# A change to a kernel

A Trainium2 kernel in raw Bass. Each change is traced through the code before it is run; then its result is given, and at the end why.

## The inputs

From the reference program:

~~~python
D_MODEL = 1024
BATCH = 1
SEQ = 256
DEPTH = 1
DEC_BATCH = 1
DEC_SEQ = 64
PAST_LEN = 512
CHUNK = 64
Q_BLOCK = 128
FOX_HD = 64
FOX_HEADS = (D_MODEL // 2) // FOX_HD
FOX_W = FOX_HEADS * FOX_HD
DIFF_HD = 64
DIFF_HEADS = (D_MODEL // 2) // (2 * DIFF_HD)
DIFF_W = DIFF_HEADS * 2 * DIFF_HD
MIX_WIDTH = FOX_W + DIFF_W
OFF_FQ = 0
OFF_FK = OFF_FQ + FOX_W
OFF_FV = OFF_FK + FOX_W
OFF_FF = OFF_FV + FOX_W
OFF_DQ = OFF_FF + FOX_HEADS
OFF_DK = OFF_DQ + DIFF_W
OFF_DV = OFF_DK + DIFF_W
IN_COLS = OFF_DV + DIFF_W
NUM_BUCKETS = 32
MAX_DISTANCE = 128
N_EXPERTS = 32
TOP_K = 4
D_FF = D_MODEL
SWIGLU_LIMIT = 7.0
SWIGLU_ALPHA = 1.702
PLE_DIM = 256
NORM_EPS = 1e-6
SUBLN_EPS = 1e-5
NEG_INF = -1e30
FORGET_BIAS_INIT = 2.0
kernel_name = "fox_diff_hybrid_moe_stream_step"
_drawn_inputs = setup_inputs
def setup_inputs(seed: int = 0) -> dict:
    key = jax.random.key(seed)
    ks = iter(jax.random.split(key, 40))
    f32 = jnp.float32
    def nrm(shape, scale=1.0):
        return jax.random.normal(next(ks), shape, f32) * scale
    inp = {}
    inp["x_prompt"] = nrm((BATCH, SEQ, D_MODEL))
    inp["x_sample"] = nrm((DEC_BATCH, DEC_SEQ, D_MODEL))
    inp["p_prompt"] = nrm((DEPTH, BATCH, SEQ, PLE_DIM))
    inp["p_sample"] = nrm((DEPTH, DEC_BATCH, DEC_SEQ, PLE_DIM))
    inp["cache_fox_k"] = nrm((DEPTH, DEC_BATCH, PAST_LEN, FOX_HEADS, FOX_HD))
    inp["cache_fox_v"] = nrm((DEPTH, DEC_BATCH, PAST_LEN, FOX_HEADS, FOX_HD))
    inp["cache_fox_logf"] = jax.nn.log_sigmoid(FORGET_BIAS_INIT + nrm((DEPTH, DEC_BATCH, PAST_LEN, FOX_HEADS)))
    inp["cache_diff_k"] = nrm((DEPTH, DEC_BATCH, PAST_LEN, DIFF_HEADS, 2, DIFF_HD))
    inp["cache_diff_v"] = nrm((DEPTH, DEC_BATCH, PAST_LEN, DIFF_HEADS, 2 * DIFF_HD))
    inp["g_mix"] = 1.0 + nrm((DEPTH, D_MODEL), 0.02)
    inp["w_in"] = nrm((DEPTH, D_MODEL, IN_COLS), D_MODEL ** -0.5)
    inp["b_forget"] = FORGET_BIAS_INIT + nrm((DEPTH, FOX_HEADS), 0.1)
    inp["diff_lambda"] = nrm((DEPTH, 4, DIFF_HD), 0.1)
    inp["diff_subln_g"] = 1.0 + nrm((DEPTH, 2 * DIFF_HD), 0.02)
    inp["rel_bias_table"] = nrm((NUM_BUCKETS, DIFF_HEADS), 0.1)
    inp["w_o"] = nrm((DEPTH, MIX_WIDTH, D_MODEL), MIX_WIDTH ** -0.5)
    inp["g_ffn"] = 1.0 + nrm((DEPTH, D_MODEL), 0.02)
    inp["w_router"] = nrm((DEPTH, D_MODEL, N_EXPERTS), D_MODEL ** -0.5)
    inp["b_router"] = nrm((DEPTH, N_EXPERTS), 0.01)
    inp["w_gate"] = nrm((DEPTH, N_EXPERTS, D_MODEL, D_FF), D_MODEL ** -0.5)
    inp["b_gate"] = nrm((DEPTH, N_EXPERTS, D_FF), 0.01)
    inp["w_up"] = nrm((DEPTH, N_EXPERTS, D_MODEL, D_FF), D_MODEL ** -0.5)
    inp["b_up"] = nrm((DEPTH, N_EXPERTS, D_FF), 0.01)
    inp["w_down"] = nrm((DEPTH, N_EXPERTS, D_FF, D_MODEL), D_FF ** -0.5)
    inp["b_down"] = nrm((DEPTH, N_EXPERTS, D_MODEL), 0.01)
    inp["g_ple"] = 1.0 + nrm((DEPTH, D_MODEL), 0.02)
    inp["w_ple_gate"] = nrm((DEPTH, D_MODEL, D_MODEL), D_MODEL ** -0.5)
    inp["w_ple_proj"] = nrm((DEPTH, PLE_DIM, D_MODEL), PLE_DIM ** -0.5)
    inp["g_final"] = 1.0 + nrm((D_MODEL,), 0.02)
    return inp
def setup_inputs(seed=0):
    import zlib
    import numpy as np
    out = dict(_drawn_inputs(seed))
    spreads = {}
    factors = {'b_gate': 8.0, 'b_up': 8.0, 'b_down': 8.0, 'g_ple': 44.966, 'g_final': 7.454}
    for name, (base, spread) in spreads.items():
        noise = np.random.default_rng([zlib.crc32(name.encode()), seed]).standard_normal(out[name].shape)
        drawn = base * np.exp(spread * noise) if base else spread * noise
        out[name] = jnp.asarray(drawn.astype(out[name].dtype))
    for name, factor in factors.items():
        out[name] = (out[name] * factor).astype(out[name].dtype)
    return out
~~~

## The kernel

This version passes the check below. Parts that the changes do not touch are left out, as marked.

~~~python
# ... lines 1 to 4 stand in the diff
from concourse import mybir
F32 = mybir.dt.float32
I32 = mybir.dt.int32
U32 = mybir.dt.uint32
ALU = mybir.AluOpType
ACT = mybir.ActivationFunctionType
AXX = mybir.AxisListType.X
P = 128
D = 1024
DC = D // P
SEQ, DEC, PAST = 256, 64, 512
NTOK = SEQ + DEC
ROWS = [128, 128, 64]
COL = [64, 192, 0]
NT = 3
FH, HD = 8, 64
DH = 4
GW = 512
# ... lines 23 to 27 left out
EPS, SUB_EPS = 1e-6, 1e-5
# ... lines 29 to 31 left out
KEYS = PAST + NTOK
SLOTS = 64
RUNS = NTOK // SLOTS
EXTRA = NTOK * TOPK // (SLOTS + 1) + 1
ITEMS = NE + EXTRA
COLS = ITEMS + 2
FAR = 4096
# ... lines 39 to 44 stand in the diff
BW = 640
def t5_ranges():
    nb, me = NB // 2, NB // 4
    rels = list(range(-(PAST + P - 1), P))
# ... lines 49 to 59 left out
def build(nc, A, O):
    ctx = ExitStack()
    with ctx:
        def sb(name, shape, dt=F32):
            return ctx.enter_context(nc.sbuf_tensor(name, shape, dt))
        def sem(name):
            return ctx.enter_context(nc.semaphore(name))
        ps = ctx.enter_context(nc.psum_tensor("ps", [P, 8, 512], F32))
        psf = ps[:, :, :].rearrange("p b n -> p (b n)")
        ring = sb("ring", [P, RING, DC * 512])
        early = sb("early", [P, 2, DC * 512])
        X = sb("X", [P, NT, D])
        H = sb("H", [P, NT, D])
        hT = sb("hT", [P, DC, NTOK])
        area = sb("area", [P, 9216])
        def piece(slot):
            return ring[:, slot, :].rearrange("p (c n) -> p c n", c=DC)
        qT = [area[:, x * 1280:(x + 1) * 1280].rearrange("p (m n) -> p m n", m=4) for x in range(2)]
        kT = [area[:, 2560 + x * 3328:2560 + (x + 1) * 3328].rearrange("p (m n) -> p m n", m=4) for x in range(2)]
        kcache = [ring[:, 5, x * 2048:(x + 1) * 2048].rearrange("p (t n) -> p t n", t=4) for x in range(2)]
        vnew = [ring[:, 5, x * 1536:(x + 1) * 1536].rearrange("p (t n) -> p t n", t=3) for x in range(2)]
        vcache = [early[:, 0, x * 2048:(x + 1) * 2048].rearrange("p (t n) -> p t n", t=4) for x in range(2)]
        relb = early[:, 1, 0:4 * BW].rearrange("p (h n) -> p h n", h=4)
        o = 4 * BW
        upto = early[:, 1, o:o + 576]
# ... lines 85 to 88 left out
        S = ring[:, 1, 0:4 * SW].rearrange("p (b n) -> p b n", b=4)
        PTs = ring[:, 2, 0:1408].rearrange("p (b n) -> p b n", b=2)
        logs = ring[:, 2, 1408:1408 + 2 * KEYS].rearrange("p (b n) -> p b n", b=2)
        krow = [ring[:, 0, x * 1536:(x + 1) * 1536].rearrange("p (t n) -> p t n", t=3) for x in range(2)]
        CT = ring[0:FH, 5, 3072:3072 + KEYS]
# ... lines 94 to 125 left out
        ident = sb("ident", [P, P])
        below = sb("below", [P, P])
        ones = sb("ones", [P, P])
# ... lines 129 to 134 left out
        subg = sb("subg", [P, P])
        z = sb("z", [P, 4, NT * FH])
        LF = sb("LF", [P, NT, FH])
        LC = sb("LC", [P, 4, FH])
        cq = sb("cq", [P, NT, FH])
# ... lines 140 to 142 left out
        ssd = sb("ssd", [P, NT, DH])
        mx = sb("mx", [P, 16, NT])
        rs = sb("rs", [P, 16, NT])
# ... lines 146 to 155 left out
        rowi = sb("rowi", [P, 1], U32)
        far = sb("far", [P, 1])
# ... lines 158 to 165 stand in the diff
        pT = ring[:, 2, 2048:2688].rearrange("p (c n) -> p c n", c=2)
        prow = ring[:, 3, 0:768].rearrange("p (t n) -> p t n", t=NT)
        gfin = ring[:, 3, 768:1792]
        tsig = ring[:, 3, 1792:2816]
        Yg = [v.rearrange("p (k n) -> p k n", n=D) for v in (ring[:, 4, :], ring[:, 5, :], area[:, 0:TOPK * D])]
        yscr = nc.dram_tensor("expert_rows", [NTOK * TOPK * 2, GW], F32, kind="Internal").ap()
        cscr = nc.dram_tensor("running_logs", [FH, KEYS], F32, kind="Internal").ap()
        rvec = nc.dram_tensor("rel_vector", [DH, 768], F32, kind="Internal").ap()
# ... lines 174 to 182 stand in the diff
        gT_ps, gT_sb = sem("gT_ps"), sem("gT_sb")
        hT_ps, hT_sb = sem("hT_ps"), sem("hT_sb")
        kc_ps, kc_sb = sem("kc_ps"), sem("kc_sb")
        ff_ps, zabs, lse, lf_ok = sem("ff_ps"), sem("zabs"), sem("lse"), sem("lf_ok")
        ct_ps, ct_sb = sem("ct_ps"), sem("ct_sb")
        u_ps, u_sb = sem("u_ps"), sem("u_sb")
        kr_ps, kr_sb = sem("kr_ps"), sem("kr_sb")
        s_ps, s_sb, exp_ok, prob_ok = sem("s_ps"), sem("s_sb"), sem("exp_ok"), sem("prob_ok")
        pt_ps, pt_sb, o_ps, o_sb = sem("pt_ps"), sem("pt_sb"), sem("o_ps"), sem("o_sb")
        sub_ss, sub_rstd, mixed_ok = sem("sub_ss"), sem("sub_rstd"), sem("mixed_ok")
# ... lines 193 to 196 left out
        items_ok, scatter_turn = sem("items_ok"), sem("scatter_turn")
        wst = [sem(f"wst{i}") for i in range(RING)]
        piece_used = sem("piece_used")
        pick_ok, sel_ok, rows_ps, rows_sb, rownum_ok = [sem(n) for n in ("pick_ok", "sel_ok", "rows_ps", "rows_sb", "rownum_ok")]
        tokT_ps, tok_ok, actT_ps, actT_ok = [sem(n) for n in ("tokT_ps", "tok_ok", "actT_ps", "actT_ok")]
        g_sb, sig_ok, up_sb, act_ok = sem("g_sb"), sem("sig_ok"), sem("up_sb"), sem("act_ok")
        y_sb, rowi_ok, y_dma, yrow_free = sem("y_sb"), sem("rowi_ok"), sem("y_dma"), sem("yrow_free")
        pair_ok, need_ok, rank_ps, table_ps = sem("pair_ok"), sem("need_ok"), sem("rank_ps"), sem("table_ps")
        tail_in = [sem(f"tail_in{i}") for i in range(3)]
# ... lines 206 to 223 stand in the diff
        wexp = [A[n][0].rearrange("e (h p c) n -> e h p c n", h=2, c=QC) for n in ("w_gate", "w_up", "w_down")]
        UNITS = [(1, u // 2, u % 2) for u in range(8)] + [(0, h // 2, h % 2) for h in range(8)]
# ... lines 226 to 233 stand in the diff
        def item(i, d=0):
            return (i[0], i[1] + d)
# ... lines 236 to 241 left out
        def down(tile, n):
            return tile[n * SLOTS:(n + 1) * SLOTS, :]
        @block.sync
        def _(sp):
            sp.dma_start(X[:, 0:2, :], A["x_prompt"][0].rearrange("(t p) n -> p t n", p=P)).then_inc(x_in, 16)
            sp.dma_start(X[0:DEC, 2, :], A["x_sample"][0]).then_inc(x_in, 16)
            for x, n in enumerate(("cache_fox_k", "cache_diff_k")):
# ... lines 249 to 284 stand in the diff
            sp.wait_ge(o_ps, NO)
            for s in (1, 2, 5):
                load(0, s)
            for r, nm in enumerate(("b_gate", "b_up", "b_down")):
# ... lines 289 to 316 left out
        def _(pool):
            g = nc.gpsimd
            n = 0
            def link(ins):
                nonlocal n
                n += 1
                ins.then_inc(pool_seq, 1)
                pool.wait_ge(pool_seq, n)
# ... lines 325 to 338 left out
            def power(tile, width, scale, eps, src_sem, src_n, dst_sem):
                pool.wait_ge(src_sem, src_n)
                link(g.tensor_scalar(tile, tile, scale, eps, ALU.mult, ALU.add))
                g.tensor_tensor(tile, tile, half[0:tile.shape[0], 0:width], ALU.pow).then_inc(dst_sem, 1)
# ... lines 343 to 347 left out
            link(g.memset(zvec, 0.0))
            link(g.memset(bvec, 0.0))
            pool.wait_ge(tab_in, 16)
            ranges, first = t5_ranges()
# ... lines 352 to 362 stand in the diff
                g.dma_start(O[nm + "_s"][0, 0], vnew[x][0:DEC, 2, :]).then_inc(out_dma, 16)
            pool.wait_ge(kr_sb, 16)
# ... lines 365 to 373 stand in the diff
            g.iota(tok4[:, :], [[TOPK * P, NT]], base=TOPK - FAR, channel_multiplier=TOPK, allow_small_or_imprecise_dtypes=True)
            link(g.iota(iota_x, [[1, EXTRA]], base=0, channel_multiplier=0, allow_small_or_imprecise_dtypes=True))
# ... lines 376 to 407 left out
        def _(act_e):
            s = nc.scalar
            n = 0
            def link(ins):
                nonlocal n
                n += 1
                ins.then_inc(act_seq, 1)
                act_e.wait_ge(act_seq, n)
# ... lines 416 to 431 left out
            s.dma_start(subg[:, :], A["diff_subln_g"].to_broadcast([P, P])).then_inc(small_in, 16)
            s.dma_start(br[:, :], A["b_router"].to_broadcast([P, NE])).then_inc(small_in, 16)
            s.dma_start(gE[:, :, :], A["g_ffn"][0].rearrange("(h p c) -> p h c", h=2, c=QC)).then_inc(small_in, 16)
            s.dma_start(wr[:, :, :], A["w_router"][0].rearrange("(c p) n -> p c n", p=P)).then_inc(small_in, 16)
            act_e.wait_ge(gT_sb, 1)
            evac_T(0, 0)
            act_e.wait_ge(zabs, 1)
            act_e.wait_ge(consts, 2)
# ... lines 440 to 459 stand in the diff
            def evac_PT(i):
                act_e.wait_ge(pt_ps, i + 1)
                if i >= 2:
                    act_e.wait_ge(o_ps, i - 1)
                s.activation(PTs[:, i % 2, 0:384], ps[:, 4, 0:384], ACT.Copy)
                s.activation(PTs[:, i % 2, 384:640], ps[:, 5, 0:256], ACT.Copy)
                s.activation(PTs[0:64, i % 2, 640:704], ps[0:64, 5, 256:320], ACT.Copy).then_inc(pt_sb, 1)
            def evac_O(i):
                act_e.wait_ge(o_ps, i + 1)
                w, c0 = (P, GW + i * P) if i < DH else (HD, (i - DH) * HD)
# ... lines 470 to 493 stand in the diff
            for t in range(NT):
                act_e.wait_ge(x1_ok, 2 * (t + 1))
                squares(1, t)
            for t in range(NT):
                r = ROWS[t]
                act_e.wait_ge(top_ok, t + 1)
                s.activation(w4[0:r, t, :], top[0:r, t, 0:TOPK], ACT.Exp, bias=wsum[0:r, 0, t:t + 1],
                             accum_out=wsum[0:r, 1, t:t + 1]).then_inc(w_exp, 1)
            def token_rows(i):
                act_e.wait_ge(rows_ps, lin(i, 1, 1))
                s.activation(tok_rows, ps[:, ROWS_BANK, :], ACT.Copy).then_inc(rows_sb, 1)
# ... lines 505 to 516 stand in the diff
            n1 = act_e.value_load(cnti[0:1, 0:1], min_val=NE - 1, max_val=ITEMS - 1)
            with act_e.Fori(0, n1) as j:
                trip((j, 1))
            act_e.wait_ge(pT_ps, 1)
            s.activation(pT, psf[:, 0:1024].rearrange("p (c n) -> p c n", c=2)[:, :, 0:NTOK], ACT.Copy).then_inc(pT_sb, 1)
            for t in range(NT):
                r = ROWS[t]
                act_e.wait_ge(pj_ps, t + 1)
# ... lines 525 to 548 left out
        def _(pe):
            T = nc.tensor
            def mm(out, lhsT, rhs, first, last):
                return T.matmul(out, lhsT, rhs, start=first, stop=last)
# ... lines 553 to 572 left out
            pe.wait_ge(kc_sb, 7)
# ... lines 574 to 578 left out
            def cumsums():
                pe.wait_ge(lf_ok, 1)
# ... lines 581 to 628 stand in the diff
                    key0 = {0: PAST + DEC, 1: PAST + DEC, 2: 0}[t]
                    cuts = [lo] + ([512] if lo < 512 < hi else []) + [hi]
                    for a0, a1 in zip(cuts, cuts[1:]):
# ... lines 632 to 640 stand in the diff
                    pe.wait_ge(pt_sb, i)
                B = S[:, OUTS[i][0] % 4, :]
                for j in range(3):
                    T.transpose(ps[:, 4, j * P:(j + 1) * P], B[:, j * P:(j + 1) * P], ident[:, :])
                for j in range(4):
                    T.transpose(ps[:, 5, j * DEC:(j + 1) * DEC], B[0:DEC, 384 + j * P:384 + (j + 1) * P], ident[0:DEC, 0:DEC])
                T.transpose(ps[0:DEC, 5, 4 * DEC:5 * DEC], B[0:DEC, 896:960], ident[0:DEC, 0:DEC]).then_inc(pt_ps, 1)
# ... lines 648 to 656 stand in the diff
                mm(ps[:, b, P:P + w], PT[:, 2 * P:3 * P], vnew[x][:, 1, c0:c0 + w], False, True)
                for j in range(4):
                    mm(ps[0:DEC, b, 2 * P:2 * P + w], PT[:, 384 + j * DEC:384 + (j + 1) * DEC], vcache[x][:, j, c0:c0 + w], j == 0, False)
# ... lines 660 to 706 stand in the diff
                r = ROWS[t]
                pe.wait_ge(rows_ok, NT + t + 1)
# ... lines 709 to 713 left out
            def logits(t):
                r = ROWS[t]
                pe.wait_ge(hn_sb, t + 1)
                pe.wait_ge(x1_ok, t + 1)
                for c in range(DC):
# ... lines 719 to 726 stand in the diff
            normed_to_T(0)
            project_out(1, 1)
# ... lines 729 to 745 left out
            def gather(i):
                pe.wait_ge(pick_ok, lin(i, 1, 1))
                for t in range(NT):
                    r = ROWS[t]
                    for n in range(2):
                        mm(down(ps[:, ROWS_BANK, :], n), pick[0:r, t, :], H[0:r, t, n * GW:(n + 1) * GW], t == 0, t == NT - 1)
                for t in range(NT):
                    r = ROWS[t]
                    for n in range(2):
                        last = mm(down(ps[:, NUM_BANK, 0:1], n), pick[0:r, t, :], slotc[0:r, t:t + 1], t == 0, t == NT - 1)
                last.then_inc(rows_ps, 1)
# ... lines 757 to 760 left out
            def tokens(i):
                pe.wait_ge(rows_sb, lin(i, 1, 1))
                columns_of(tok_rows, TOK_BANK).then_inc(tokT_ps, 1)
            def bias(r, b):
# ... lines 765 to 773 left out
            def trip(i):
# ... lines 775 to 779 left out
                bias(1, U_BANK)
                product(i, 2, tokT, U_BANK)
                product(i, 3, tokT, U_BANK)
# ... lines 783 to 795 stand in the diff
            mm(ps[0:1, TAB_BANK, 101:102], need, ones[:, 0:1], True, True).then_inc(rank_ps, 1)
            tokens(FIRST)
            pe.wait_ge(pair_ok, 1)
            mm(ps[0:1, TAB_BANK, 128:128 + EXTRA], eid, pairs, True, True)
            mm(ps[:, TAB_BANK, 160:160 + EXTRA], pair_of, pairs, True, True).then_inc(table_ps, 1)
# ... lines 801 to 845 left out
        def _(dve):
            V = nc.vector
            n = 0
            def link(ins):
                nonlocal n
                n += 1
                ins.then_inc(dve_seq, 1)
                dve.wait_ge(dve_seq, n)
# ... lines 854 to 873 left out
            V.scalar_tensor_tensor(z[:, 1, :], z[:, 0, :], -1.0, z[:, 0, :], ALU.mult, ALU.max).then_inc(zabs, 1)
            dve.wait_ge(lse, 1)
            V.scalar_tensor_tensor(LF[:, :, :].rearrange("p t h -> p (t h)"), z[:, 0, :], 0.0, z[:, 3, :], ALU.min, ALU.subtract).then_inc(lf_ok, 1)
            for i in range(2):
                ins = V.tensor_tensor(dlam[:, 128 * i:128 * i + 64], dlam[:, 128 * i:128 * i + 64], dlam[:, 128 * i + 64:128 * i + 128], ALU.mult)
# ... lines 879 to 888 stand in the diff
            link(V.tensor_scalar(subg[:, :], subg[:, :], 1.0 - LAMBDA_INIT, None, ALU.mult))
            dve.wait_ge(rel_in, 16)
            link(V.memset(relb[0:CHUNK, :, 576:640], NEG))
            def new_key_rows():
                for g8 in range(8):
# ... lines 894 to 901 stand in the diff
                if u >= 4:
                    dve.wait_ge(pt_ps, OUT_OF[u - 4] + 1)
                o = 512 * score_bank(u)
                h = u - 2 * DH
                if x == 0:
                    dve.wait_ge(logs_in[h % 2], 16 * (h // 2 + 1))
                for t in range(NT):
                    r = ROWS[t]
                    src, dst = psf[0:r, o + SC[t][0]:o + SC[t][1]], S[0:r, u % 4, SC[t][0]:SC[t][1]]
                    if x == 1:
                        ins = V.tensor_tensor(dst, src, relb[0:r, m, BC[t][0]:BC[t][1]], ALU.add)
                    else:
                        k0 = 0 if t == 2 else PAST + DEC
# ... lines 915 to 931 left out
            def weights(i):
                us = OUTS[i]
                dve.wait_ge(exp_ok, us[-1] + 1)
                for u in us:
                    for t in range(NT):
                        r = ROWS[t]
                        ins = V.reciprocal(ri[0:r, u, t:t + 1], rs[0:r, u, t:t + 1])
                if len(us) == 1:
                    ins.then_inc(prob_ok, 1)
                    return
                link(ins)
                for t in range(NT):
                    r = ROWS[t]
                    ins = V.scalar_tensor_tensor(cc[0:r, i, t:t + 1], rs[0:r, us[0], t:t + 1], lam[0:r, 1:2], ri[0:r, us[1], t:t + 1], ALU.mult, ALU.mult)
                link(ins)
                for t in range(NT):
                    r = ROWS[t]
# ... lines 949 to 977 stand in the diff
                src = ps[0:r, 2 * t + h, :] if t < 2 else down(ps[:, 4, :], h)
                V.tensor_tensor(X[0:r, t, h * GW:(h + 1) * GW], src, X[0:r, t, h * GW:(h + 1) * GW], ALU.add).then_inc(x1_ok, 1)
            def normed_T(t):
                r = ROWS[t]
                dve.wait_ge(hn_ps, t + 1)
                V.tensor_tensor(hT[:, :, COL[t]:COL[t] + r], psf[:, 6 * 512:8 * 512].rearrange("p (c n) -> p c n", n=P)[:, :, 0:r],
                                gT[:, 8:16].unsqueeze(2).to_broadcast([P, DC, r]), ALU.mult).then_inc(hn_sb, 1)
# ... lines 985 to 1143 left out
    arrays, ins, outs = {}, {}, {}
# ... lines 1145 to 1147 left out
        ins[name] = nc.dram_tensor("in_" + name, arr.shape, F32, kind="ExternalInput").ap()
    for name, shape in _OUTS:
        outs[name] = nc.dram_tensor("out_" + name, shape, F32, kind="ExternalOutput").ap()
# ... lines 1151 to 1159 left out
~~~

## The check

Each version is built for the chip and then run in the instruction-level simulator with its race detector on. The run must end, and the outputs must be finite and agree with the reference within bounds. A version can fail by a data race, a semaphore race, a deadlock, NaN or inf, wrong values, a read of memory that it has not written, or a refusal by the build. The simulator fills memory that was never written with NaN and refuses most reads of bytes that still belong to an earlier tile. The race detector takes semaphore waits and drains, with what follows from them, as order. Queue order serves between TensorE's matmuls and transposes, except in the row-tile case below; on another engine it does not order a compute instruction's write after an earlier compute instruction's read, whatever the distance. It also counts as data races, when nothing orders them, two engines on one PSUM bank and 32-partition quadrant, reads included; two matmuls from different row tiles of one tiling mode into one bank and quadrant; and two Pool instructions in which different Q7 cores both read or both write the same 16 partitions, the cores being counted from each operand's start partition. A wait on an engine's compute instruction covers its earlier compute instructions. Most reads of SBUF or PSUM bytes last written under another tensor's name are refused, padding included.

## Change 1, to the kernel above

~~~diff
--- before.py
+++ after.py
@@ -1,4 +1,5 @@
 from contextlib import ExitStack
+import itertools
 import math
 import numpy as np
 import concourse.bass as bass
@@ -39,6 +40,7 @@
 RING = 6
 PPI = 6
 QC = 4
+CHUNK_SLOTS = 8
 SC = [(0, 128), (128, 384), (384, 960)]
 SW = 960
 BC = [(512, 640), (384, 640), (0, 576)]
@@ -158,8 +160,12 @@
         gE = sb("gE", [P, 2, QC])
         itemtab = sb("itemtab", [1, COLS], I32)
         cnti = sb("cnti", [1, 1], I32)
-        bvec = area[0:DH, 0:768]
-        zvec = area[0:DH, 768:1536]
+        bvec = ring[0:DH, 2, 3072:3840]
+        zvec = ring[0:DH, 1, 0:768]
+        squares_of = ring[:, 2, 3072:4096].rearrange("p (t n) -> p t n", t=2)
+        chunks = ring[:, 3:5, :].rearrange("p b n -> p (b n)")
+        wv = piece(0)
+        wout = [piece(3), piece(4)]
         wple = early[:, :, :].rearrange("p b n -> p (b n)").rearrange("p (c n) -> p c n", c=DC)
         ple = ring[:, 0, 0:NT * D].rearrange("p (t n) -> p t n", t=NT)
         wproj = ring[:, 2, 0:2048].rearrange("p (c n) -> p c n", c=2)
@@ -174,9 +180,9 @@
         rscr = nc.dram_tensor("rel_by_distance", [DH, P, 769], F32, kind="Internal").ap()
         x_in, g_in, small_in, kc_in, vc_in, ff_in, tab_in = [sem(n) for n in ("x_in", "g_in", "small_in", "kc_in", "vc_in", "ff_in", "tab_in")]
         bias_in, rel_out, rel_rows, rel_in, out_dma = [sem(n) for n in ("bias_in", "rel_out", "rel_rows", "rel_in", "out_dma")]
-        wpre = [sem(f"wpre{i}") for i in range(8)]
+        wqk = [sem(f"wqk{i}") for i in range(CHUNK_SLOTS)]
+        wv_in, wout_in = sem("wv_in"), sem("wout_in")
         consts = sem("consts")
-        relvec = sem("relvec")
         logs_out, logs_in = sem("logs_out"), [sem("logs_in0"), sem("logs_in1")]
         dve_seq, act_seq, pool_seq = sem("dve_seq"), sem("act_seq"), sem("pool_seq")
         sumsq, rstd_ok, rows_ok = sem("sumsq"), sem("rstd_ok"), sem("rows_ok")
@@ -206,18 +212,32 @@
         yg = [sem(f"yg{i}") for i in range(NT)]
         x2_ok, pT_ps, pT_sb, pj_ps, pj_sb, gt_ps, tg_ok, x3_ok = [sem(n) for n in ("x2_ok", "pT_ps", "pT_sb", "pj_ps", "pj_sb", "gt_ps", "tg_ok", "x3_ok")]
         block = ctx.enter_context(nc.Block())
-        PRE_SLOT = [0, 1, 2, 3, 4, 0, 3, 4]
         OFF_D = OFF_FF + FH
-        PRE_COL = [OFF_D, OFF_D + GW, OFF_D + 2 * GW, 0, GW, 2 * GW]
-        GROUPS = [4, 8, 11, 15, 19, 22]
-        PRODUCTS = [(pc, m) for pc, kind in enumerate("qkvqkv") for m in range(3 if kind == "v" else 4)]
-        FILL = [1, 1, 2, 1, 2, 1, 2, 1]
-        FILLED = [GROUPS[2] + sum(FILL[:u]) for u in range(len(FILL) + 1)]
+        OFF = {(1, "q"): OFF_D, (1, "k"): OFF_D + GW, (1, "v"): OFF_D + 2 * GW, (0, "q"): 0, (0, "k"): GW, (0, "v"): 2 * GW}
+        PRODUCTS = [(1, "q", 0), (1, "k", 0),
+                    (1, "q", 1), (1, "k", 1), (1, "v", 0), (1, "v", 1), (1, "v", 2),
+                    (1, "q", 2), (1, "k", 2),
+                    (1, "q", 3), (1, "k", 3), (0, "v", 0),
+                    (0, "q", 0), (0, "k", 0), (0, "v", 1),
+                    (0, "v", 2), (0, "q", 1), (0, "k", 1),
+                    (0, "q", 2), (0, "k", 2),
+                    (0, "q", 3), (0, "k", 3)]
+        BEFORE, EARLY = 2, 7
+        FILL = [5, 2, 3, 3, 3, 2, 2, 0, 0]
+        FILLED = [BEFORE + sum(FILL[:p]) for p in range(len(FILL) + 1)]
         assert FILLED[-1] == len(PRODUCTS)
+        CHUNKS = [i for i, (x, kind, m) in enumerate(PRODUCTS) if kind != "v"]
         def product_bank(i):
-            return i % 6 if i < GROUPS[2] else 2 + i % 2
+            return (4, 7, 4, 7, 5, 6, 4)[i] if i < EARLY else 7
+        def bank_before(i):
+            return max([k for k in range(i) if product_bank(k) == product_bank(i)], default=None)
+        def chunk(k):
+            o = (k % CHUNK_SLOTS) * DC * P
+            return chunks[:, o:o + DC * P].rearrange("p (c n) -> p c n", c=DC)
+        def out_bank(i):
+            return 6 + (i % 2 if i >= 8 else 0)
         def score_bank(u):
-            return 2 * (u % 2) if u >= len(FILL) else 0
+            return 2 * (u % 2)
         OUT_PRE = 10 * 16
         w_in = A["w_in"][0].rearrange("(c p) n -> p c n", p=P)
         w_o = A["w_o"][0].rearrange("(c p) n -> p c n", p=P)
@@ -226,8 +246,9 @@
         OUTS = [(2 * i, 2 * i + 1) for i in range(DH)] + [(8 + h,) for h in range(FH)]
         OUT_OF = {u: i for i, us in enumerate(OUTS) for u in us}
         NU, NO = len(UNITS), len(OUTS)
-        def ends(u):
-            return OUT_OF[u] if 0 <= u < NU and OUTS[OUT_OF[u]][-1] == u else None
+        PAIRS = NU // 2
+        def outs_of(p):
+            return [i for i, us in enumerate(OUTS) if 0 <= p < PAIRS and us[0] // 2 == p]
         def lin(i, m, a=0):
             reg, c = i
             return c * m + a if reg is None else reg * m + (c * m + a)
@@ -249,36 +270,43 @@
                 sp.dma_start(kcache[x], A[n].rearrange(RE[n], p=P)).then_inc(kc_in, 16)
             sp.dma_start(wff[:, :, :], w_in[:, :, OFF_FF:OFF_FF + FH]).then_inc(ff_in, 16)
             sp.dma_start(LC[:, :, :], A["cache_fox_logf"][0, 0].rearrange("(t p) h -> p t h", p=P)).then_inc(ff_in, 16)
-            def load_pre(i):
-                src = w_in[:, :, PRE_COL[i]:PRE_COL[i] + GW] if i < 6 else w_o[:, :, (i - 6) * GW:(i - 5) * GW]
-                sp.dma_start(piece(PRE_SLOT[i]), src).then_inc(wpre[i], 16)
-            for i in range(5):
-                load_pre(i)
+            def load_chunk(k):
+                x, kind, m = PRODUCTS[CHUNKS[k]]
+                o = OFF[x, kind] + m * P
+                sp.dma_start(chunk(k), w_in[:, :, o:o + P]).then_inc(wqk[k % CHUNK_SLOTS], 16)
+            def load_values(x):
+                sp.dma_start(wv, w_in[:, :, OFF[x, "v"]:OFF[x, "v"] + GW]).then_inc(wv_in, 16)
+            for k in range(4):
+                load_chunk(k)
+            load_values(1)
+            for k in range(4, CHUNK_SLOTS):
+                load_chunk(k)
             for x, n in enumerate(("cache_fox_v", "cache_diff_v")):
                 sp.dma_start(vcache[x], A[n].rearrange(RE[n], p=P)).then_inc(vc_in, 16)
-            sp.wait_ge(relvec, 1)
-            sp.dma_start(rvec[:, :], bvec).then_inc(rel_out, 16)
-            sp.wait_ge(rel_out, 16)
-            rows = rvec.unsqueeze(0).to_broadcast([P, DH, 768])
-            sp.dma_start(rscr.rearrange("h p n -> p h n")[:, :, 0:768], rows).then_inc(rel_rows, 16)
-            sp.wait_ge(rel_rows, 16)
-            skew = bass.AP(rscr.tensor, P - 1, [[768, P], [769 * P, DH], [1, BW]])
-            sp.dma_start(relb, skew).then_inc(rel_in, 16)
-            for i in range(5, 8):
-                sp.wait_ge(u_ps, GROUPS[(0, 3, 4)[i - 5]])
-                load_pre(i)
             def load(e, s):
                 src = wexp[s // 2][bass.ds(e, 1), s % 2].rearrange("a p c n -> (a p) c n") if not isinstance(e, int) else wexp[s // 2][e, s % 2]
                 sp.dma_start(ring[:, s, :].rearrange("p (c n) -> p c n", c=QC), src).then_inc(wst[s], 16)
             def wait_used(i, s):
                 sp.wait_ge(piece_used, lin(i, PPI, s + 1))
+            def load_logs(h):
+                if h >= 2:
+                    sp.wait_ge(s_sb, 2 * DH + h - 1)
+                sp.dma_start(logs[:, h % 2, :], cscr[h:h + 1, :].to_broadcast([P, KEYS])).then_inc(logs_in[h % 2], 16)
             sp.wait_ge(ct_sb, 1)
             sp.dma_start(cscr[:, :], CT).then_inc(logs_out, 16)
             sp.wait_ge(logs_out, 16)
-            for h in range(FH):
-                if h >= 2:
-                    sp.wait_ge(s_sb, 2 * DH + h - 1)
-                sp.dma_start(logs[:, h % 2, :], cscr[h:h + 1, :].to_broadcast([P, KEYS])).then_inc(logs_in[h % 2], 16)
+            load_logs(0)
+            load_logs(1)
+            sp.wait_ge(u_ps, EARLY)
+            load_values(0)
+            for k in range(CHUNK_SLOTS, len(CHUNKS)):
+                sp.wait_ge(u_ps, CHUNKS[k - CHUNK_SLOTS] + 1)
+                load_chunk(k)
+            for h in range(2, FH):
+                load_logs(h)
+            sp.wait_ge(u_ps, len(PRODUCTS))
+            for h in range(2):
+                sp.dma_start(wout[h], w_o[:, :, h * GW:(h + 1) * GW]).then_inc(wout_in, 16)
             sp.wait_ge(out_dma, OUT_PRE)
             load(0, 0)
             sp.wait_ge(mixed_ok, 1)
@@ -352,11 +380,19 @@
             for b, lo, hi in ranges:
                 lo, hi = lo - first, hi - first + 1
                 last = g.tensor_scalar(bvec[:, lo:hi], zvec[:, lo:hi], tabT[:, b:b + 1], None, ALU.add)
-            last.then_inc(relvec, 1)
+            link(last)
+            g.dma_start(rvec[:, :], bvec).then_inc(rel_out, 16)
+            pool.wait_ge(rel_out, 16)
+            g.dma_start(rscr.rearrange("h p n -> p h n")[:, :, 0:768], rvec.unsqueeze(0).to_broadcast([P, DH, 768])).then_inc(rel_rows, 16)
+            pool.wait_ge(rel_rows, 16)
+            skew = bass.AP(rscr.tensor, P - 1, [[768, P], [769 * P, DH], [1, BW]])
+            g.dma_start(relb, skew).then_inc(rel_in, 16)
             pool.wait_ge(lf_ok, 1)
             g.dma_start(O["logf_p"][0, 0].rearrange("(t p) n -> p t n", p=P), LF[:, 0:2, :]).then_inc(out_dma, 16)
             g.dma_start(O["logf_s"][0, 0], LF[0:DEC, 2, :]).then_inc(out_dma, 16)
-            pool.wait_ge(u_ps, GROUPS[2])
+            for t in range(NT):
+                r = ROWS[t]
+                power(ssd[0:r, t, :], DH, 1.0 / P, SUB_EPS, sub_ss, t + 1, sub_rstd)
             pool.wait_ge(u_sb, 22)
             for x, nm in ((0, "fv"), (1, "dv")):
                 g.dma_start(O[nm + "_p"][0, 0].rearrange("(t p) h -> p t h", p=P), vnew[x][:, 0:2, :]).then_inc(out_dma, 16)
@@ -365,9 +401,6 @@
             for x, nm in ((0, "fk"), (1, "dk")):
                 g.dma_start(O[nm + "_p"][0, 0].rearrange("(t p) h -> p t h", p=P), krow[x][:, 0:2, :]).then_inc(out_dma, 16)
                 g.dma_start(O[nm + "_s"][0, 0], krow[x][0:DEC, 2, :]).then_inc(out_dma, 16)
-            for t in range(NT):
-                r = ROWS[t]
-                power(ssd[0:r, t, :], DH, 1.0 / P, SUB_EPS, sub_ss, t + 1, sub_rstd)
             pool.wait_ge(o_sb, NO)
             g.iota(iota_s, [[1, SLOTS]], base=0, channel_multiplier=0, allow_small_or_imprecise_dtypes=True)
             g.iota(iota_e, [[1, NE]], base=0, channel_multiplier=0, allow_small_or_imprecise_dtypes=True)
@@ -440,20 +473,20 @@
             link(s.activation(z[:, 2, :], z[:, 1, :], ACT.Exp, scale=-1.0))
             s.activation(z[:, 3, :], z[:, 2, :], ACT.Ln, bias=ones[:, 0:1]).then_inc(lse, 1)
             def evac_product(i):
-                pc, m = PRODUCTS[i]
-                x, kind = 1 - pc // 3, "qkv"[pc % 3]
+                x, kind, m = PRODUCTS[i]
                 act_e.wait_ge(u_ps, i + 1)
                 b = product_bank(i)
                 if kind == "q":
-                    if i == 0:
-                        act_e.wait_ge(rel_out, 16)
                     ins = s.activation(qT[x][:, m, :], ps[:, b, 0:NTOK], ACT.Copy, scale=SCALE)
                 elif kind == "k":
                     ins = s.activation(kT[x][:, m, PAST:KEYS], ps[:, b, 0:NTOK], ACT.Copy)
+                elif m < 2:
+                    ins = s.activation(vnew[x][:, m, :], ps[:, b, :], ACT.Copy)
                 else:
-                    ins = s.activation(vnew[x][0:ROWS[m], m, :], ps[0:ROWS[m], b, :], ACT.Copy)
+                    for n in range(2):
+                        ins = s.activation(vnew[x][0:DEC, m, n * 256:(n + 1) * 256], down(ps[:, b, 0:256], n), ACT.Copy)
                 ins.then_inc(u_sb, 1)
-            for i in range(GROUPS[2]):
+            for i in range(BEFORE):
                 evac_product(i)
             act_e.wait_ge(zabs, 2)
             s.activation(lam[:, 2:4], lam[:, 0:2], ACT.Exp).then_inc(lse, 1)
@@ -470,24 +503,34 @@
                 for t in range(NT):
                     r = ROWS[t]
                     u = OUTS[i][0]
-                    last = s.activation(H[0:r, t, c0:c0 + w], ps[0:r, 6 + i % 2, t * P:t * P + w], ACT.Copy,
+                    last = s.activation(H[0:r, t, c0:c0 + w], ps[0:r, out_bank(i), t * P:t * P + w], ACT.Copy,
                                         scale=ri[0:r, u, t:t + 1])
                 last.then_inc(o_sb, 1)
-            for u in range(NU + 4):
-                if u < NU:
-                    act_e.wait_ge(s_sb, u + 1)
-                    for t in range(NT):
-                        r = ROWS[t]
-                        v = S[0:r, u % 4, SC[t][0]:SC[t][1]]
-                        last = s.activation(v, v, ACT.Exp, bias=mx[0:r, u, t:t + 1], accum_out=rs[0:r, u, t:t + 1])
-                    last.then_inc(exp_ok, 1)
-                if ends(u - 2) is not None:
-                    evac_PT(ends(u - 2))
-                if ends(u - 3) is not None:
-                    evac_O(ends(u - 3))
-                if u < len(FILL):
-                    for i in range(FILLED[u], FILLED[u + 1]):
+            def exponents(u):
+                act_e.wait_ge(s_sb, u + 1)
+                for t in range(NT):
+                    r = ROWS[t]
+                    v = S[0:r, u % 4, SC[t][0]:SC[t][1]]
+                    last = s.activation(v, v, ACT.Exp, bias=mx[0:r, u, t:t + 1], accum_out=rs[0:r, u, t:t + 1])
+                last.then_inc(exp_ok, 1)
+            for p in range(PAIRS + 1):
+                fills = iter(range(FILLED[p], FILLED[p + 1]))
+                outs = outs_of(p - 1)
+                for i in itertools.islice(fills, 1):
+                    evac_product(i)
+                if p < PAIRS:
+                    exponents(2 * p)
+                if not outs:
+                    exponents(1)
+                for j, o in enumerate(outs):
+                    evac_PT(o)
+                    if j == 0 and p < PAIRS:
+                        exponents(2 * p + 1)
+                    for i in itertools.islice(fills, 1):
                         evac_product(i)
+                    evac_O(o)
+                for i in fills:
+                    evac_product(i)
             for j, c in enumerate((4, 5, 6, 7, 0, 1, 2, 3)):
                 act_e.wait_ge(hT_ps, DC + j + 1)
                 s.activation(hT[:, c, :], ps[:, c, 0:NTOK], ACT.Copy).then_inc(hT_sb, 1)
@@ -505,12 +548,12 @@
             def trip(i):
                 act_e.wait_ge(g_sb, lin(i, 1, 1))
                 s.activation(sig, gate, ACT.Sigmoid, scale=ALPHA).then_inc(sig_ok, 1)
+                token_rows(item(i, 1))
                 act_e.wait_ge(actT_ps, lin(i, 1, 1))
                 s.activation(actT.rearrange("p c n s -> p (c n s)"), ps[:, ACT_BANK, :], ACT.Copy).then_inc(actT_ok, 1)
                 act_e.wait_ge(yrow_free, lin(i, 1, 1))
                 act_e.wait_ge(piece_used, lin(i, PPI, 6))
                 s.activation(yrow, ps[:, Y_BANK, :], ACT.Copy).then_inc(y_sb, 1)
-                token_rows(item(i, 1))
             token_rows(FIRST)
             trip(FIRST)
             act_e.wait_ge(items_ok, 1)
@@ -581,48 +624,49 @@
                 pe.wait_ge(consts, 2)
                 pe.wait_ge(kc_sb, 8)
                 for i in range(4):
-                    mm(ps[0:FH, 6, i * P:PAST], LC[:, i, :], upto[:, 0:PAST - i * P], i == 0, i == 3)
+                    mm(ps[0:FH, 5, i * P:PAST], LC[:, i, :], upto[:, 0:PAST - i * P], i == 0, i == 3)
                 for i in range(4):
-                    mm(ps[0:FH, 7, 0:DEC], LC[:, i, :], ones[:, 0:DEC], i == 0, False)
-                mm(ps[0:FH, 7, 0:DEC], LF[0:DEC, 2, :], upto[0:DEC, 0:DEC], False, True)
-                mm(ps[0:FH, 7, DEC:DEC + SEQ], LF[:, 0, :], upto[:, 0:SEQ], True, False)
-                mm(ps[0:FH, 7, DEC + P:DEC + SEQ], LF[:, 1, :], upto[:, 0:P], False, True)
+                    mm(ps[0:FH, 6, 0:DEC], LC[:, i, :], ones[:, 0:DEC], i == 0, False)
+                mm(ps[0:FH, 6, 0:DEC], LF[0:DEC, 2, :], upto[0:DEC, 0:DEC], False, True)
+                mm(ps[0:FH, 6, DEC:DEC + SEQ], LF[:, 0, :], upto[:, 0:SEQ], True, False)
+                mm(ps[0:FH, 6, DEC + P:DEC + SEQ], LF[:, 1, :], upto[:, 0:P], False, True)
                 q = NTOK
-                mm(ps[:, 7, q:q + FH], upto[:, 0:P], LF[:, 0, :], True, True)
-                mm(ps[:, 7, q + FH:q + 2 * FH], ones[:, :], LF[:, 0, :], True, False)
-                mm(ps[:, 7, q + FH:q + 2 * FH], upto[:, 0:P], LF[:, 1, :], False, True)
+                mm(ps[:, 6, q:q + FH], upto[:, 0:P], LF[:, 0, :], True, True)
+                mm(ps[:, 6, q + FH:q + 2 * FH], ones[:, :], LF[:, 0, :], True, False)
+                mm(ps[:, 6, q + FH:q + 2 * FH], upto[:, 0:P], LF[:, 1, :], False, True)
                 for i in range(4):
-                    mm(ps[0:DEC, 7, q + 2 * FH:q + 3 * FH], ones[:, 0:DEC], LC[:, i, :], i == 0, False)
-                mm(ps[0:DEC, 7, q + 2 * FH:q + 3 * FH], upto[0:DEC, 0:DEC], LF[0:DEC, 2, :], False, True).then_inc(ct_ps, 1)
+                    mm(ps[0:DEC, 6, q + 2 * FH:q + 3 * FH], ones[:, 0:DEC], LC[:, i, :], i == 0, False)
+                mm(ps[0:DEC, 6, q + 2 * FH:q + 3 * FH], upto[0:DEC, 0:DEC], LF[0:DEC, 2, :], False, True).then_inc(ct_ps, 1)
             def project(i):
-                pc, m = PRODUCTS[i]
-                if i == 0 or PRODUCTS[i - 1][0] != pc:
-                    pe.wait_ge(wpre[pc], 16)
-                W = piece(PRE_SLOT[pc])
-                if i < 6:
-                    pe.wait_ge(kc_sb, i + 1)
-                elif i < GROUPS[2]:
-                    pe.wait_ge(u_sb, i - 5)
+                x, kind, m = PRODUCTS[i]
+                b = product_bank(i)
+                if kind == "v":
+                    pe.wait_ge(wv_in, 16 * (2 - x))
                 else:
-                    pe.wait_ge(u_sb, max(i - 1, GROUPS[2]))
-                b = product_bank(i)
+                    k = CHUNKS.index(i)
+                    pe.wait_ge(wqk[k % CHUNK_SLOTS], 16 * (k // CHUNK_SLOTS + 1))
+                if bank_before(i) is not None:
+                    pe.wait_ge(u_sb, bank_before(i) + 1)
+                elif b in (5, 6):
+                    pe.wait_ge(ct_sb, 1)
                 for c in range(DC):
-                    if pc % 3 == 2:
-                        r = ROWS[m]
-                        last = mm(ps[0:r, b, :], hT[:, c, COL[m]:COL[m] + r], W[:, c, :], c == 0, c == DC - 1)
+                    if kind != "v":
+                        last = mm(ps[:, b, 0:NTOK], chunk(k)[:, c, :], hT[:, c, :], c == 0, c == DC - 1)
+                    elif m < 2:
+                        last = mm(ps[:, b, :], hT[:, c, COL[m]:COL[m] + P], wv[:, c, :], c == 0, c == DC - 1)
                     else:
-                        last = mm(ps[:, b, 0:NTOK], W[:, c, m * P:(m + 1) * P], hT[:, c, :], c == 0, c == DC - 1)
+                        for n in range(2):
+                            last = mm(down(ps[:, b, 0:256], n), hT[:, c, 0:DEC], wv[:, c, n * 256:(n + 1) * 256], c == 0, c == DC - 1)
                 last.then_inc(u_ps, 1)
-            for i in range(GROUPS[2]):
+            pe.wait_ge(kc_sb, 8)
+            for i in range(BEFORE):
                 project(i)
-                if i + 1 == GROUPS[0]:
-                    cumsums()
-            def scores(u):
-                x, m, hb = UNITS[u]
-                pb = 64 * hb
-                if u > 0:
-                    pe.wait_ge(s_sb, u if u <= len(FILL) else u - 1)
-                o = 512 * score_bank(u)
+            cumsums()
+            def scores(p):
+                x, m, hb = UNITS[2 * p]
+                pe.wait_ge(u_sb, PRODUCTS.index((x, "k", m)) + 1)
+                if p > 0:
+                    pe.wait_ge(s_sb, 2 * p)
                 parts = []
                 for t in range(NT):
                     lo, hi = SC[t]
@@ -632,9 +676,11 @@
                         parts.append((t, a0, a1, key0 + a0 - lo))
                 for n, (t, a0, a1, k0) in enumerate(parts):
                     r = ROWS[t]
-                    out = psf[0:r, o + a0:o + a1]
-                    last = mm(out, qT[x][pb:pb + HD, m, COL[t]:COL[t] + r], kT[x][pb:pb + HD, m, k0:k0 + a1 - a0], True, True)
-                last.then_inc(s_ps, 1)
+                    for hb in range(2):
+                        pb, o = 64 * hb, 512 * score_bank(hb)
+                        last = mm(psf[0:r, o + a0:o + a1], qT[x][pb:pb + HD, m, COL[t]:COL[t] + r], kT[x][pb:pb + HD, m, k0:k0 + a1 - a0], True, True)
+                        if n == len(parts) - 1:
+                            last.then_inc(s_ps, 1)
             def transpose_probs(i):
                 pe.wait_ge(prob_ok, i + 1)
                 if i >= 1:
@@ -648,9 +694,11 @@
             def values(i):
                 x, w, c0 = (1, P, i * P) if i < DH else (0, HD, (i - DH) * HD)
                 pe.wait_ge(pt_sb, i + 1)
-                if i >= 2:
-                    pe.wait_ge(o_sb, i - 1)
-                b = 6 + i % 2
+                b = out_bank(i)
+                if i == 9:
+                    pe.wait_ge(u_sb, len(PRODUCTS))
+                elif i > 0:
+                    pe.wait_ge(o_sb, i - 1 if i > 9 else i)
                 PT = PTs[:, i % 2, :]
                 mm(ps[:, b, 0:w], PT[:, 0:P], vnew[x][:, 0, c0:c0 + w], True, True)
                 mm(ps[:, b, P:P + w], PT[:, P:2 * P], vnew[x][:, 0, c0:c0 + w], True, False)
@@ -660,47 +708,47 @@
                 mm(ps[0:DEC, b, 2 * P:2 * P + w], PT[0:DEC, 640:704], vnew[x][0:DEC, 2, c0:c0 + w], False, True).then_inc(o_ps, 1)
             def new_key_rows():
                 pe.wait_ge(u_sb, len(PRODUCTS))
+                pe.wait_ge(s_sb, NU)
                 for g8 in range(8):
                     x, m = g8 // 4, g8 % 4
-                    if g8 >= 2:
-                        pe.wait_ge(kr_sb, 2 * (g8 - 1))
+                    if g8 >= 4:
+                        pe.wait_ge(kr_sb, 2 * (g8 - 3))
                     for t in range(NT):
                         r = ROWS[t]
-                        last = T.transpose(ps[0:r, 2 + g8 % 2, t * P:(t + 1) * P], kT[x][:, m, PAST + COL[t]:PAST + COL[t] + r], ident[:, :])
+                        last = T.transpose(ps[0:r, g8 % 4, t * P:(t + 1) * P], kT[x][:, m, PAST + COL[t]:PAST + COL[t] + r], ident[:, :])
                     last.then_inc(kr_ps, 1)
-            pe.wait_ge(u_sb, GROUPS[1])
-            for u in range(NU + 3):
-                if u < NU:
-                    if u == len(FILL):
-                        pe.wait_ge(u_sb, len(PRODUCTS))
-                    if u == len(FILL) + 1:
-                        pe.wait_ge(kr_sb, 16)
-                    scores(u)
-                if u == 2:
-                    pe.wait_ge(u_sb, GROUPS[2])
+            for p in range(PAIRS + 1):
+                if p < PAIRS:
+                    scores(p)
+                if p == 1:
+                    pe.wait_ge(u_sb, EARLY)
                     pe.wait_ge(ct_sb, 1)
                     pe.wait_ge(vc_in, 32)
-                if u == len(FILL):
+                fills = iter(range(FILLED[p], FILLED[p + 1]))
+                for i in itertools.islice(fills, 1):
+                    project(i)
+                for o in outs_of(p - 1):
+                    transpose_probs(o)
+                    for i in itertools.islice(fills, 1):
+                        project(i)
+                    values(o)
+                for i in fills:
+                    project(i)
+                if p == PAIRS - 1:
                     new_key_rows()
-                if ends(u - 3) is not None:
-                    values(ends(u - 3))
-                if ends(u - 2) is not None:
-                    transpose_probs(ends(u - 2))
-                if u < len(FILL):
-                    for i in range(FILLED[u], FILLED[u + 1]):
-                        project(i)
             pe.wait_ge(o_sb, NO)
             pe.wait_ge(mixed_ok, 1)
+            pe.wait_ge(kr_sb, 16)
             rows_to_T(1, (4, 5, 6, 7, 0, 1, 2, 3), lambda c: None)
             def project_out(t, h):
                 r = ROWS[t]
                 for c in range(DC):
-                    last = mm(ps[0:r, 2 * t + h, :], hT[:, c, COL[t]:COL[t] + r], piece(PRE_SLOT[6 + h])[:, c, :], c == 0, c == DC - 1)
+                    last = mm(ps[0:r, 2 * t + h, :], hT[:, c, COL[t]:COL[t] + r], wout[h][:, c, :], c == 0, c == DC - 1)
                 last.then_inc(wo_ps, 1)
             def project_out_sample():
                 for c in range(DC):
                     for h in range(2):
-                        last = mm(down(ps[:, 4, :], h), hT[:, c, 0:DEC], piece(PRE_SLOT[6 + h])[:, c, :], c == 0, c == DC - 1)
+                        last = mm(down(ps[:, 4, :], h), hT[:, c, 0:DEC], wout[h][:, c, :], c == 0, c == DC - 1)
                         if c == DC - 1:
                             last.then_inc(wo_ps, 1)
             def normed_to_T(t):
@@ -719,8 +767,7 @@
                     last = mm(ps[0:r, t, 0:NE], hT[:, c, COL[t]:COL[t] + r], wr[:, c, :], c == 0, c == DC - 1)
                 last.then_inc(lg_ps, 1)
             pe.wait_ge(hT_sb, 2 * DC)
-            pe.wait_ge(wpre[6], 16)
-            pe.wait_ge(wpre[7], 16)
+            pe.wait_ge(wout_in, 32)
             project_out(0, 0)
             project_out(0, 1)
             project_out(1, 0)
@@ -783,13 +830,13 @@
                 if i is not FIRST:
                     pe.wait_ge(y_sb, lin(i, 1))
                 bias(2, Y_BANK)
+                gather(item(i, 1))
                 pe.wait_ge(act_ok, lin(i, 1, 1))
                 columns_of(act, ACT_BANK).then_inc(actT_ps, 1)
+                tokens(item(i, 1))
                 pe.wait_ge(actT_ok, lin(i, 1, 1))
                 product(i, 4, actT, Y_BANK)
                 product(i, 5, actT, Y_BANK)
-                gather(item(i, 1))
-                tokens(item(i, 1))
             gather(FIRST)
             pe.wait_ge(need_ok, 1)
             mm(ps[:, TAB_BANK, 100:101], below[:, :], need, True, True)
@@ -879,10 +926,10 @@
             link(ins)
             V.tensor_reduce(lam[:, 0:2], dlam.rearrange("p (a n) -> p a n", a=2)[:, :, 0:64], AXX, ALU.add).then_inc(zabs, 1)
             dve.wait_ge(ct_ps, 1)
-            V.tensor_copy(CT[:, 0:PAST], ps[0:FH, 6, :])
-            V.tensor_copy(CT[:, PAST:KEYS], ps[0:FH, 7, 0:NTOK])
-            V.tensor_copy(cq[:, 0:2, :].rearrange("p t h -> p (t h)"), ps[:, 7, NTOK:NTOK + 2 * FH])
-            V.tensor_copy(cq[0:DEC, 2, :], ps[0:DEC, 7, NTOK + 2 * FH:NTOK + 3 * FH]).then_inc(ct_sb, 1)
+            V.tensor_copy(CT[:, 0:PAST], ps[0:FH, 5, :])
+            V.tensor_copy(CT[:, PAST:KEYS], ps[0:FH, 6, 0:NTOK])
+            V.tensor_copy(cq[:, 0:2, :].rearrange("p t h -> p (t h)"), ps[:, 6, NTOK:NTOK + 2 * FH])
+            V.tensor_copy(cq[0:DEC, 2, :], ps[0:DEC, 6, NTOK + 2 * FH:NTOK + 3 * FH]).then_inc(ct_sb, 1)
             dve.wait_ge(lse, 2)
             link(V.tensor_tensor(lam[:, 0:1], lam[:, 3:4], lam[:, 2:3], ALU.subtract))
             link(V.tensor_scalar(lam[:, 1:2], lam[:, 0:1], -LAMBDA_INIT, None, ALU.add))
@@ -894,8 +941,8 @@
                     x, m = g8 // 4, g8 % 4
                     dve.wait_ge(kr_ps, g8 + 1)
                     V.tensor_copy(krow[x][:, 0:2, m * P:(m + 1) * P],
-                                  ps[:, 2 + g8 % 2, 0:2 * P].rearrange("p (t n) -> p t n", t=2)).then_inc(kr_sb, 1)
-                    V.tensor_copy(krow[x][0:DEC, 2, m * P:(m + 1) * P], ps[0:DEC, 2 + g8 % 2, 2 * P:3 * P]).then_inc(kr_sb, 1)
+                                  ps[:, g8 % 4, 0:2 * P].rearrange("p (t n) -> p t n", t=2)).then_inc(kr_sb, 1)
+                    V.tensor_copy(krow[x][0:DEC, 2, m * P:(m + 1) * P], ps[0:DEC, g8 % 4, 2 * P:3 * P]).then_inc(kr_sb, 1)
             def scores(u):
                 x, m, hb = UNITS[u]
                 dve.wait_ge(s_ps, u + 1)
@@ -949,29 +996,31 @@
                     c = slice(*SC[t])
                     ins = V.scalar_tensor_tensor(S[0:r, us[0] % 4, c], S[0:r, us[1] % 4, c], cc[0:r, i, t:t + 1], S[0:r, us[0] % 4, c], ALU.mult, ALU.add)
                 ins.then_inc(prob_ok, 1)
-            for u in range(NU + 1):
-                if u < NU:
-                    scores(u)
-                if u == len(FILL):
-                    new_key_rows()
-                if ends(u - 1) is not None:
-                    weights(ends(u - 1))
-                if u == 13:
+            for p in range(PAIRS):
+                scores(2 * p)
+                scores(2 * p + 1)
+                for o in outs_of(p):
+                    weights(o)
+                if p == 5:
                     dve.wait_ge(o_sb, DH)
+                    for t in range(NT):
+                        r = ROWS[t]
+                        if t == 2:
+                            dve.wait_ge(sub_ss, 1)
+                        for hh in range(DH):
+                            v = H[0:r, t, GW + hh * P:GW + (hh + 1) * P]
+                            ins = V.scalar_tensor_tensor(squares_of[0:r, t % 2, hh * P:(hh + 1) * P], v, 1.0, v, ALU.mult, ALU.mult,
+                                                         accum_out=ssd[0:r, t, hh:hh + 1])
+                        ins.then_inc(sub_ss, 1)
+                if p == 6:
+                    dve.wait_ge(sub_rstd, NT)
                     for t in range(NT):
                         r = ROWS[t]
                         for hh in range(DH):
                             v = H[0:r, t, GW + hh * P:GW + (hh + 1) * P]
-                            ins = V.scalar_tensor_tensor(hT[0:r, 2 * t + hh // 2, hh % 2 * P:(hh % 2 + 1) * P], v, 1.0, v, ALU.mult, ALU.mult,
-                                                         accum_out=ssd[0:r, t, hh:hh + 1])
-                        ins.then_inc(sub_ss, 1)
-            dve.wait_ge(sub_rstd, NT)
-            for t in range(NT):
-                r = ROWS[t]
-                for hh in range(DH):
-                    v = H[0:r, t, GW + hh * P:GW + (hh + 1) * P]
-                    ins = V.scalar_tensor_tensor(v, v, ssd[0:r, t, hh:hh + 1], subg[0:r, :], ALU.mult, ALU.mult)
-            ins.then_inc(mixed_ok, 1)
+                            ins = V.scalar_tensor_tensor(v, v, ssd[0:r, t, hh:hh + 1], subg[0:r, :], ALU.mult, ALU.mult)
+                    ins.then_inc(mixed_ok, 1)
+            new_key_rows()
             def add_out(t, h):
                 r = ROWS[t]
                 dve.wait_ge(wo_ps, 2 * t + h + 1)
~~~

### Trace

1. Hunks in order.
 - Import of `itertools`; `CHUNK_SLOTS = 8`.
 - `bvec` and `zvec` move from `area` to ring slots 2 and 1. New views: `squares_of` (slot 2), `chunks` (slots 3, 4), `wv` (slot 0), `wout` (slots 3, 4).
 - `wpre` and `relvec` go; `wqk`, `wv_in`, `wout_in` come.
 - New product list, fill schedule and bank functions; scores run in pairs.
 - SP queue: chunk, value, log and `wout` loads.
 - Pool: relative-bias DMAs move here; the `ssd` power moves ahead of the value and key output DMAs.
 - ACT: evacuations and loop reordered; `token_rows(next)` moves earlier in `trip`.
 - PE: cumsums to banks 5/6, `project`, `scores`, `values`, `new_key_rows`, main loop; gather and tokens earlier in `trip`.
 - DVE: CT copies, key-row banks, pair loop, squares and mix at p 5 and 6.

2. Counts. `PRODUCTS` has 2+5+2+3+3+3+2+2 = 22 entries. `FILLED` = 2, 7, 9, 12, 15, 18, 20, 22, 22, 22, so the assert holds. `CHUNKS` = 0,1,2,3,7,8,9,10,12,13,16,17,18,19,20,21. A chunk is 8·128 = 1024 floats, and eight fill slots 3 and 4 exactly.

3. Does a chunk load overwrite a chunk still in use, or wait in a circle? Load k≥8 waits `u_ps >= CHUNKS[k - 8] + 1`, so the old chunk's matmuls are done. The largest such wait is 11, and products 0 to 10 use only chunks 0 to 7. Product 11 is a value product that needs `wv_in` 32; `load_values(0)` is issued after `u_ps` 7, when products 4, 5, 6 have read the old `wv`. Each `wqk` semaphore has one DMA in flight, since load k+8 follows chunk k's product, which waited on load k. Closed.

4. Ring bytes. Slot 2: `PTs` 0..1408, `logs` 1408..3072, `bvec` and `squares_of` from 3072. Slot 1: `zvec` under `S`. DVE passes `rel_in` 16 before any score, and Pool issues the DMA counted there only after `link(last)` and the waits on `rel_out` and `rel_rows`; so reads of `zvec` and `bvec` precede `S` and `squares_of`. `squares_of` at t=2 reuses t=0's half after `dve.wait_ge(sub_ss, 1)`. SP's expert load into slot 2 waits `o_ps` 12, reached through `prob_ok` from later DVE work. `krow` overlays `wv`, but PE's `new_key_rows` waits `u_sb` 22, so `wv` is finished. `wout` loads wait `u_ps` 22. No overlap is left open.

5. Are the new early banks clean? Products 0 to 6 use 4,7,4,7,5,6,4. Before them `pe.wait_ge(kc_sb, 8)` covers the cache transposes. Products 4 and 5 have no predecessor in their banks and wait `ct_sb` 1, after DVE's copies out of 5 and 6; product 6 waits `u_sb` 3. Which bank the forget logits use stands in left-out lines; cumsums write bank 6 only after `lf_ok`, and products 0 and 1 take 4 and 7. Later products all use 7, each waiting on its predecessor's evacuation.

6. Is product 6 legal? Its halves write partitions 0..63 and 64..127 of bank 4 through `down`. Each starts at c==0, and the PSUM page of the Trainium skill makes zero regions per bank and quadrant, so the interleaved starts do not clear each other. ACT copies 256 columns of each half into `vnew[x][0:DEC, m, ...]`: 512 columns in total, partitions 0..63. Values are right.

7. Scores in pairs. hb 0 writes banks 0,1 from row tile 0; hb 1 writes 2,3 from row tile 64. Do different row tiles share a bank? No: `score_bank(hb)` gives 0 and 2, and 960 columns stay in two banks. The wait `s_sb >= 2*p` covers both previous units. Key products are 1,3,8,10,13,17,19,21; 1 comes before the loop, each of the others lies in a fill before its pair, and its q product precedes it on ACT.

8. Output banks. `values(0..7)` use bank 6 and wait `o_sb >= i`; i=0 follows `u_sb` 7. `values(8)` waits 8; `values(9)` takes bank 7 after `u_sb` 22; `values(10)` waits `o_sb` 9 and `values(11)` 10, the last users of their banks. Transposes in 4 and 5 first run after `u_sb` 7, then after `pt_sb`. Closed.

9. Deadlock at p=1. PE scores pair 1 after `s_sb` 2 and `u_sb` 4, projects 7, transposes out 0 (`prob_ok` 1), projects 8 (needs `u_sb` 8), then runs values 0. ACT evacuates 7, exponentiates 2, evacuates PT 0, exponentiates 3, evacuates 8, then O 0. Every wait names something earlier in the other queue. At p=2, DVE `scores(4)` waits `pt_ps` 1, given in PE's p=1.

10. At p=5, PE order is product 18, T4, product 19, V4, T5, V5; ACT is 18, exp 10, PT4, exp 11, 19, O4, PT5, O5. DVE scores 10 and 11 wait `pt_ps` 4, then `o_sb` 4 from ACT p=4. Pool then waits only on `sub_ss`, its earlier wait being `lf_ok`, so `sub_rstd` comes at DVE p=6. Logs for heads 2 to 7 wait `s_sb` 9 to 14, each one unit behind the reuse. Progress continues.

11. Last trips. At p=7, PE's `new_key_rows` waits `s_sb` 16; DVE scores 14 and 15 need `pt_ps` 7 and 8 from PE p=6. DVE's weights 10 and 11 need exp 14 and 15 on ACT, which need no key rows. Then DVE drains the four banks; g8=4 waits `kr_sb` 2. p=8 does outs 10 and 11. `pe.wait_ge(kr_sb, 16)` precedes the next use of banks 0 to 3.

12. Mixing. The in-place write of H waits `sub_rstd`, which Pool reaches through `sub_ss`, so the squares' reads are complete. `mixed_ok` now comes earlier, yet later `evac_O` writes touch only H columns below 512, and PE also waits `o_sb` 12. The SP loads that follow still wait `o_ps` 12.

13. Expert trip. `gather(item(i, 1))` precedes `act_ok`, and ACT's `token_rows(next)` precedes `actT`. Can this circle? PE gather needs only `pick_ok`; ACT has already given `sig_ok`, so the act path needs no further ACT step. `tok_rows` was read by the previous `tokens`, before the gather whose `rows_ps` ACT awaits. `rows_sb` protects ROWS_BANK. Whether DVE reads NUM_BANK before it posts the next pick, whether Pool's or DVE's pick waits on `y_sb`, and whether TOK_BANK differs from ACT_BANK, stand in left-out lines. That is the remaining uncertainty.

14. Weighing. No printed line yields a fault. The riskiest new access is the early gather into ROWS_BANK and NUM_BANK; for ROWS_BANK `pe.wait_ge(rows_sb, lin(i, 1, 1))` in the preceding `tokens` closes it, and `pick_ok` is the only printed guard for NUM_BANK. The overlays and the pair loop close on `rel_in`, `u_sb`, `pt_ps` and `s_sb`. The forecast is a pass, with the unseen expert trip as the main doubt (a race or a hang).

Verdict before the run: it passes the check (chance of passing: 76 in 100).

### Result

The version passed the check. It also gave the right result on a Trainium2 chip.

## Why change 1 passed

A near version failed with a data race:

~~~text
RaceCondition: Single-core race (core 0)
WRITE(ring) without proper synchronization with prior op WRITE(ring) which is DVE instruction #211, but this WRITE is only synchronized with DVE instructions through #204.
Prior Instruction I-2330 : DVE TensorScalarPtr wait:S[o_sb]>=4 out=[dt.float32@ring_set+11264:[[24576, 128], [1, 128]], dt.float32@ssd_set:[[12, 128], [1, 1]]] in=[dt.float32@H_set+512:[[3072, 128], [1, 128]], 1, dt.float32@H_set+512:[[3072, 128], [1, 128]]] op0=AluOpType.mult reverse0=False op1=AluOpType.mult reverse1=False apply_transpose=False is_tensor_scalar_addr=False is_scalar_tensor_tensor=True is_tensor_tensor_scan=False negate_second_output=False 
[cut]
~~~

From that version to this one:

~~~diff
--- before.py
+++ after.py
@@ -163,5 +163,5 @@
         bvec = ring[0:DH, 2, 3072:3840]
         zvec = ring[0:DH, 1, 0:768]
-        squares_of = ring[:, 2, 3072:3584]
+        squares_of = ring[:, 2, 3072:4096].rearrange("p (t n) -> p t n", t=2)
         chunks = ring[:, 3:5, :].rearrange("p b n -> p (b n)")
         wv = piece(0)
@@ -739,4 +739,5 @@
             pe.wait_ge(o_sb, NO)
             pe.wait_ge(mixed_ok, 1)
+            pe.wait_ge(kr_sb, 16)
             rows_to_T(1, (4, 5, 6, 7, 0, 1, 2, 3), lambda c: None)
             def project_out(t, h):
@@ -1005,7 +1006,9 @@
                     for t in range(NT):
                         r = ROWS[t]
+                        if t == 2:
+                            dve.wait_ge(sub_ss, 1)
                         for hh in range(DH):
                             v = H[0:r, t, GW + hh * P:GW + (hh + 1) * P]
-                            ins = V.scalar_tensor_tensor(squares_of[0:r, hh * P:(hh + 1) * P], v, 1.0, v, ALU.mult, ALU.mult,
+                            ins = V.scalar_tensor_tensor(squares_of[0:r, t % 2, hh * P:(hh + 1) * P], v, 1.0, v, ALU.mult, ALU.mult,
                                                          accum_out=ssd[0:r, t, hh:hh + 1])
                         ins.then_inc(sub_ss, 1)
~~~

The easiest break is the scratch `squares_of`. Before the change, each DVE square wrote its own columns of `hT` (`2 * t + hh // 2`, `hh % 2`), so no two writes met. The change moves the scratch to two 512-column halves at the end of ring slot 2, for three values of t. Halves 0 and 1 take t=0 and t=1; t=2 rewrites half 0. The line `dve.wait_ge(sub_ss, 1)` before t=2 orders that rewrite: the last t=0 instruction posts `sub_ss`, and a wait on it covers the earlier ones.

The near version had one 512-column scratch and no `sub_ss` wait on DVE; the other added line, `pe.wait_ge(kr_sb, 16)`, guards PSUM banks and not these bytes. Its message names the prior write at `ring_set+11264`, which is 2·4096 + 3072, with the accumulator at the start of `ssd_set`: t=0, hh=0. The later write is cut from the message; it is likely t=1, hh=0, at the same bytes. It was synchronized only through DVE #204, short of #211.

The deciding rule comes from the message: DVE queue order alone did not order those writes. The Trainium skill's VectorE page also says the DRAIN is no data-visibility fence, though its measurements there are of reads after writes. The near version on a chip: not run.

Earlier bytes in the same place close on `rel_in`, which follows Pool's waits on `rel_out` and `rel_rows`.

The trace in hindsight. The forecast was right. Step 4 decided it: it found t=2's reuse of t=0's half and the `dve.wait_ge(sub_ss, 1)` that orders it, on the scratch that raced in the near version, where the later write was likely t=1's.

Step 10 is false in "each one unit behind the reuse". Head 2 waits `s_sb` 9, which is unit 8 done, and its logs serve unit 10; head 7 waits 14, unit 13, and serves unit 15. The gap is two units. Its conclusion of progress stands.

Step 13 left NUM_BANK, TOK_BANK and the pick's other waits to left-out lines; step 5 did so for the bank of the forget logits. The pass settles these for the simulator's detector, and the chip run gave the right result.

To carry over. When a change moves throwaway outputs from distinct columns to a shared scratch, find the first iteration that rewrites the same bytes and check that a semaphore wait or an explicit drain, not DVE queue order, covers the earlier write.
